# A change to a kernel

A Trainium2 kernel in raw Bass. Each change is traced through the code before it is run; then its result is given, and at the end why.

## The inputs

From the reference program:

~~~python
D_MODEL = 1024
BATCH = 1
SEQ = 128
DEPTH = 1
DEC_BATCH = 1
DEC_SEQ = 1024
PAST_LEN = 128
GRID_W = 64
CHUNK = 128
EPS = 1e-6
SSD_HEADS = 8
SSD_HEADDIM = 64
SSD_WIDTH = SSD_HEADS * SSD_HEADDIM
SSD_GROUPS = 2
SSD_STATE = 128
SSD_CONV = 5
XBC_DIM = SSD_WIDTH + 2 * SSD_GROUPS * SSD_STATE
RET_HEADS = 8
RET_KDIM = 64
RET_VDIM = 64
RET_QK_WIDTH = RET_HEADS * RET_KDIM
RET_V_WIDTH = RET_HEADS * RET_VDIM
ROPE_BASE = 10000.0
MIX_WIDTH = SSD_WIDTH + RET_V_WIDTH
PROJ_WIDTH = SSD_WIDTH + XBC_DIM + 2 * SSD_HEADS + 2 * RET_QK_WIDTH + 2 * RET_V_WIDTH
PEER_HEADS = 8
PEER_NKEYS = 128
PEER_EXPERTS = PEER_NKEYS * PEER_NKEYS
PEER_QDIM = 256
PEER_HALF = PEER_QDIM // 2
PEER_TOPK = 16
PEER_BLOCK = 128
kernel_name = 'hybrid_ssd_retention_peer_diffusion_step'
~~~

The reference program's inputs, by name, type and shape:

~~~text
x_prompt: float32 [1, 128, 1024]
x_sample: float32 [1, 1024, 1024]
state_ssd_fwd: float32 [1, 1, 8, 64, 128]
state_ssd_bwd: float32 [1, 1, 8, 64, 128]
state_ret_fwd: float32 [1, 1, 8, 64, 64]
state_ret_bwd: float32 [1, 1, 8, 64, 64]
c: float32 [1, 1024]
c_ctx: float32 [1024]
w_mod: float32 [1, 1024, 6144]
b_mod: float32 [1, 6144]
ln1_w: float32 [1, 1024]
w_in: float32 [1, 1024, 3600]
conv_w: float32 [1, 5, 1024]
conv_b: float32 [1, 1024]
dt_bias_f: float32 [1, 8]
dt_bias_b: float32 [1, 8]
a_log_f: float32 [1, 8]
a_log_b: float32 [1, 8]
d_skip: float32 [1, 8]
ssm_norm_w: float32 [1, 512]
ret_logit_f: float32 [1, 8]
ret_logit_b: float32 [1, 8]
ret_gn_w: float32 [1, 512]
ret_gn_b: float32 [1, 512]
w_out: float32 [1, 1024, 1024]
ln2_w: float32 [1, 1024]
peer_wq: float32 [1, 1024, 2048]
peer_keys: float32 [1, 8, 2, 128, 128]
peer_u: float32 [1, 16384, 1024]
peer_v: float32 [1, 16384, 1024]
lnf_w: float32 [1024]
~~~

## The kernel

This version passes the check below. Parts that the changes do not touch are left out, as marked.

~~~python
from contextlib import ExitStack
import numpy as np
import concourse.bass as bass
from concourse import mybir
F32 = mybir.dt.float32
F32R = mybir.dt.float32r
U32 = mybir.dt.uint32
BF16 = mybir.dt.bfloat16
ALU = mybir.AluOpType
ACT = mybir.ActivationFunctionType
AXX = mybir.AxisListType.X
UPTO = 99
P = 128
D = 1024
KD = D // P
NT = 9
T = NT * P
GT = 3
DENSE = NT - GT
TE = DENSE * P
HEADS = 8
HD = 64
W_ = HEADS * HD
# ... lines 24 to 28 left out
TW = 432
TC = 6 * TW
SBUF_END = 224 * 1024 - 32
CH0 = 3 * W_ + D + NT * 96 + W_
EPS = 1e-6
NKEY = 128
TOPK = 16
NSEL = HEADS * TOPK
NEG = -1e30
LOW = -3.0e38
NR = NT + 1
RSC = HD ** -0.5
class Chain:
    def __init__(self, eng, sem):
        self.eng, self.sem, self.base, self.n, self.per = eng, sem, 0, 0, None
    def step(self, n):
        if isinstance(n, int) and n == 0:
            self.n = 0
            return
        if self.per is None:
            self.per = self.n
        assert self.n == self.per
        self.base, self.n = n * self.per, 0
    def link(self, ins):
        ins.then_inc(self.sem, 1)
        self.n += 1
        self.eng.wait_ge(self.sem, self.base + self.n)
class Ctx:
    pass
def new_sem(nc, ctx, name, sems):
    sems.append(ctx.enter_context(nc.semaphore(name)))
    return sems[-1]
def clear_sems(nc, sems):
    nums = sorted(s.num for s in sems)
    with nc.Block() as block:
        @block.gpsimd
        def _(pool):
            first = nums[0]
            for a, b in zip(nums, nums[1:] + [None]):
                if b != a + 1:
                    pool.sem_clear(range(first, a + 1))
# ... lines 70 to 231 stand in the diff
    whole = ctx.enter_context(nc.sbuf_tensor(name, shape, F32))
    return whole, nc.alloc_sbuf_tensor_at(name + "_rest", shape, F32R, offset=off)
def project_in(nc, g):
    PAD = TAPS // 2
    WID = T + 4 * PAD
    LAT = P + 2 * PAD
    TG = 384
    NB = XBC // P
    NQ = 3
    NG = TC // TW
    with ExitStack() as ctx:
# ... lines 243 to 253 stand in the diff
        cw, cb = sb("cw", [P, NB, TAPS]), sb("cb", [P, NB])
        wt, wt_lo = zip(*(twin(nc, ctx, f"wt{i}", [P, KD, TW]) for i in range(2)))
        wt_hi = [sb(f"wt_hi{i}", [P, KD, TW], F32R) for i in range(2)]
        st = [sb(f"st{i}", [P, TW]) for i in range(NQ)]
        padded, chain_sem, chain_sem_v = sem("padded"), sem("chain"), sem("chainv")
        small, wx_loaded, wt_loaded = g.pi_small, g.pi_wx, g.pi_wt
        block_done, banks_free, pre_ready, pre_free = sem("block"), sem("banksfree"), sem("pre"), sem("prefree")
        conv_done, acc_free, silu_done = sem("conv"), sem("accfree"), sem("silu")
        cv_stored = [sem("cvst0"), sem("cvst1")]
        tile_done, tile_copied, group_done = sem("tile"), sem("tilecopied"), sem("group")
        st_stored = [sem(f"st{i}") for i in range(NQ)]
        wv, tv = (w.rearrange("(k p) n -> p k n", p=P) for w in (g.w_xbc, g.w_tok))
        wm, cb2 = [sb(f"wmr{i}", [P, D]) for i in range(2)], sb("cboth", [P, 2, D])
        col, bcol, lnc = sb("modcol", [P, 4, KD, 2]), sb("bmodcol", [P, 4, KD, 2]), sb("lnc2", [P, KD, 2])
# ... lines 268 to 274 stand in the diff
        ef, eb, mneg = (b[:, 0:HEADS * P].rearrange("p (h c) -> p h c", h=HEADS) for b in (pre[0], acc[0], cv[0]))
        x, cum = g.dt_x, g.cum
        dt_in, dt_ready, lnd_ready, mask_ready, x_ready, u_ready, w_ready, l_ready, a_ready = (
            sem(n) for n in ("dtin", "dt", "lnd", "mask", "x", "u", "w", "l", "a"))
        la_ready, sums_done, cum_ready, exps_done, seg_done, seg_exp = (
            sem(n) for n in ("la", "sums", "cum", "exps", "seg", "segexp"))
        sums = g.ps[3][:, 0:2 * 16 * NR]
        both_sums, all_sums = sums[:, 0:16 * NR], sums[:, 16 * NR:].rearrange("p (r c) -> p r c", r=NR)
        wx_hi_ready, wx_lo_ready, wt_hi_ready, wt_lo_ready = (sem(n) for n in ("wxhi", "wxlo", "wthi", "wtlo"))
        f = lambda ap: ap.bitcast(F32)
        ctx.callback(clear_sems, nc, sems)
        block = ctx.enter_context(nc.Block())
        @block.gpsimd
        def _(pool):
            for s in range(2):
                for a, b in ((0, PAD), (PAD + P, 3 * PAD + P), (WID - PAD, WID)):
# ... lines 291 to 298 stand in the diff
                for s in range(2):
                    pool.wait_ge(block_done, i * 2 + s + 1)
                    pool.dma_start(wx[s][:], wv[:, :, bass.ds(i * (2 * P) + (2 + s) * P, P)]).then_inc(wx_loaded[s], 16)
            for j in range(2, NG):
                pool.wait_ge(group_done, j - 1)
                pool.dma_start(wt[j % 2][:], tv[:, :, j * TW:(j + 1) * TW]).then_inc(wt_loaded[j % 2], 16)
        @block.sync
        def _(sp):
            for seq in range(2):
                sp.dma_start(cb2[:, seq], bcast_rows(g.c_rows[seq])).then_inc(mod_small, 16)
            sp.dma_start(bcol[:], g.b_mod_cols).then_inc(mod_small, 16)
            sp.dma_start(lnc[:], g.ln_cols[:, 1]).then_inc(mod_small, 16)
# ... lines 311 to 314 left out
            with sp.Fori(0, NB // 2) as i:
                for s in range(2):
                    sp.wait_ge(silu_done, i * 2 + s + 1)
                    sp.dma_start(g.xbc_d[bass.ds(i * (2 * P) + s * P, P), :], cv[s][:]).then_inc(cv_stored[s], 16)
            def load_mod(n):
                if n >= 2:
                    sp.wait_ge(mod_done, 2 * (n - 1))
                sp.dma_start(wm[n % 2][:], g.w_modT[n]).then_inc(wm_loaded[n % 2], 16)
# ... lines 323 to 325 left out
            for dst, src in ((x[:, NT, :], g.ret_logits), (bias, g.dt_biases), (alog, g.a_logs), (tri, g.tri_d),
                             (mneg, g.mneg_d.rearrange("p i (q c) -> p (i q) c", c=P))):
                sp.dma_start(dst, src).then_inc(dt_in, 16)
            for grp in range(NG):
# ... lines 330 to 336 left out
                for t in range(NT):
# ... lines 338 to 341 left out
                    if grp == NG - 1 and t == 5:
                        sp.wait_ge(mod_rows, 1)
                        for i, part in enumerate((2, 5)):
                            for seq in range(2):
                                sp.dma_start(g.mod_d[seq, part * D:(part + 1) * D].rearrange("(k p) -> k p", p=P),
                                             mrow[:, 2 * i + seq, :]).then_inc(mod_stored, 16)
# ... lines 348 to 350 left out
            for s in range(NQ):
                sp.wait_ge(st_stored[s], 16 * (NG * NT // NQ + 1))
        @block.tensor
        def _(pe):
            with pe.Fori(0, NB // 2) as i:
                for s in range(2):
                    pe.wait_ge(wx_lo_ready, i * 2 + s + 1)
# ... lines 358 to 364 stand in the diff
                                               start=(k == 0 and m == 0), stop=(k == KD - 1 and m == 2))
                    mm.then_inc(block_done, 1)
            pe.wait_ge(banks_free, NB + 1)
            def group(grp, s):
                pe.wait_ge(wt_lo_ready, grp + 1)
                for t in range(NT):
                    rows = slice(t * P, (t + 1) * P)
# ... lines 372 to 390 left out
                    if (grp, t) == (5, 2):
                        pe.wait_ge(mod_all, 1)
                        pe.wait_ge(seg_exp, 1)
                        for i, part in enumerate((0, 3)):
                            for seq in range(2):
                                mm = pe.transpose(g.ps[7][0:KD, (2 * i + seq) * P:(2 * i + seq + 1) * P], col[:, part, :, seq], g.ident[:])
                        mm.then_inc(mod_turned, 1)
                pe.wait_ge(tile_done, grp * NT + NT)
                pe.sem_inc(group_done, 1)
            for grp in range(NG):
                group(grp, grp % 2)
        @block.scalar
        def _(act):
            act.sem_inc(banks_free, 2)
            def split_x(n, s, i):
                act.wait_ge(wx_loaded[s], i * 16 + 16)
                act.activation(wx_hi[s][:], wx[s][:], ACT.Copy).then_inc(wx_hi_ready, 1)
# ... lines 408 to 418 stand in the diff
                act.wait_ge(block_done, n + 1)
                act.wait_ge(pre_free, n + 1)
                act.activation(pre[s][:, PAD:PAD + P], g.ps[3 * s][:, 0:P], ACT.Copy)
                act.activation(pre[s][:, 3 * PAD + P:3 * PAD + TG], g.ps[3 * s][:, P:TG], ACT.Copy)
                for q in range(1, T // TG):
                    z = act.activation(pre[s][:, 3 * PAD + q * TG:3 * PAD + (q + 1) * TG], g.ps[3 * s + q][:, 0:TG], ACT.Copy)
# ... lines 425 to 427 left out
            def silu(n, s, i):
                act.wait_ge(conv_done, n + 1)
                act.wait_ge(cv_stored[s], i * 16 + 16)
                act.activation(cv[s][:, 0:P], acc[s][:, 0:P], ACT.Silu, bias=cb[:, bass.ds(n, 1)]).then_inc(chain_sem, 1)
                act.activation(cv[s][:, P:T], acc[s][:, LAT:LAT + T - P], ACT.Silu, bias=cb[:, bass.ds(n, 1)]).then_inc(chain_sem, 1)
                act.wait_ge(chain_sem, n * 2 + 2)
                act.sem_inc(silu_done, 1)
# ... lines 435 to 445 left out
            def group(grp, tiles):
                for t in tiles:
# ... lines 448 to 451 left out
                    act.activation(st[t % NQ][:], g.ps[t % NQ][:, 0:TW], ACT.Copy).then_inc(tile_copied, 1)
                    decays(grp, t)
            def decays(grp, t):
# ... lines 455 to 459 left out
                if (grp, t) == (1, 6):
                    act.activation(g.mask[:].rearrange("p i c -> p (i c)"), mneg.rearrange("p h c -> p (h c)"), ACT.Copy)
                    act.activation(g.eye[:], g.ident[:], ACT.Copy).then_inc(mask_ready, 1)
# ... lines 463 to 482 left out
            act.wait_ge(mod_small, 64)
            act.activation(cb2[:], cb2[:], ACT.Silu).then_inc(mod_silu, 1)
# ... lines 485 to 489 left out
        def _(dve):
            dve.sem_inc(pre_free, 2)
            dve.sem_inc(acc_free, 2)
            def rest_x(n, s):
                dve.wait_ge(wx_hi_ready, n + 1)
                dve.tensor_tensor(wx_lo[s][:], wx[s][:], f(wx_hi[s][:]), ALU.subtract).then_inc(wx_lo_ready, 1)
# ... lines 496 to 507 stand in the diff
                dve.wait_ge(acc_free, n + 1)
                N = WID - 2 * PAD
                for tap in range(TAPS):
                    w = cw[:, bass.ds(n, 1), tap]
# ... lines 512 to 529 left out
            own = Chain(dve, mod_chain)
# ... lines 531 to 569 left out
            dve.wait_ge(mod_silu, 1)
            for j in range(2, 6):
                for n in range((j - 2) * KD, (j - 1) * KD):
# ... lines 573 to 575 left out
                    for seq, junk in enumerate((wx[0][:].rearrange("p k c -> p (k c)"), wm[n % 2][:])):
                        dve.tensor_tensor_reduce(junk, wm[n % 2][:], cb2[:, seq], 1.0, 0.0, ALU.mult, ALU.add,
                                                 col[:, n // KD, n % KD, seq:seq + 1]).then_inc(mod_done, 1)
# ... lines 579 to 594 left out
    mm = pe.matmul(bank[:], g.eye[:], g.mask[:, q // 2], start=True, stop=False, skip_group_check=True)
    for h in range(4):
        mm = pe.matmul(bank[:, h * P:(h + 1) * P], g.cum[:, r, 4 * q + h:4 * q + h + 1].broadcast_to([P, P]), g.ident[:],
                       start=False, stop=(h == 3), skip_group_check=True)
# ... lines 599 to 606 left out
def chunk_terms(nc, g):
    QK, V = slice(0, 2 * W_), 2 * W_
    with ExitStack() as ctx:
        sb = lambda n, s, d=F32: ctx.enter_context(nc.sbuf_tensor(n, s, d))
        sems = []
        sem = lambda n: new_sem(nc, ctx, f"ch_{n}", sems)
# ... lines 613 to 621 left out
        small, zeroed, loaded, latent_in = g.ch_small, sem("zeroed"), g.ch_loaded, sem("latent")
# ... lines 623 to 630 left out
        block = ctx.enter_context(nc.Block())
# ... lines 632 to 690 left out
        def _(pool):
            pool.memset(g.SB[:, 0, :], 0.0).then_inc(zeroed, 1)
            pool.memset(g.SBr[:, 0, :], 0.0).then_inc(zeroed, 1)
            pool.wait_ge(small, 32)
            for n in range(NT):
                t, s = ORDER[n], n % 2
                pool.wait_ge(loaded[n % 3], 32 * (n // 3 + 1))
                if n:
                    pool.wait_ge(fw_done, n)
                v = tk[n % 3][:, V:V + W_]
                pool.tensor_tensor(h8(vwb[:]), h8(v), heads_bcast(g.WD[:, NT, 8:16]), ALU.mult)
                pool.tensor_tensor(h8(vwf[:]), h8(v), heads_bcast(g.WD[:, NT, 0:8]), ALU.mult).then_inc(vw_ready, 1)
                pool.wait_ge(xB_ready, n + 1)
                pool.tensor_tensor(h8(xwf[:]), h8(xB[s][:, 0:W_]), row8(g.WD, t, 0), ALU.mult).then_inc(xwf_ready, 1)
                if n:
                    pool.wait_ge(y_ready, n)
                pool.tensor_tensor(ys[:], xB[s][:, 0:W_], skip[:], ALU.mult).then_inc(skip_ready, 1)
        @block.vector
        def _(dve):
            own = Chain(dve, chain)
            link = own.link
            dve.wait_ge(small, 32)
            def turn(n):
                t, s = ORDER[n], n % 2
                dve.wait_ge(loaded[n % 3], 32 * (n // 3 + 1))
                qk = tk[n % 3][:, QK]
                v4 = lambda ap, i: ap.rearrange("p (h f i c) -> p h f i c", f=2, i=2, c=16)[:, :, :, i, :]
                sin = rope[:, t, 64:96].rearrange("p (f c) -> p f c", f=2).unsqueeze(1).broadcast_to([P, 16, 2, 16])
                dve.tensor_tensor(rp[:].rearrange("p (h c) -> p h c", c=HD), qk.rearrange("p (h c) -> p h c", c=HD),
                                  rope[:, t, 0:64].unsqueeze(1).broadcast_to([P, 16, HD]), ALU.mult)
                dve.tensor_tensor(v4(rt[:], 0), v4(qk, 1), sin, ALU.mult)
                link(dve.tensor_tensor(v4(rt[:], 1), v4(qk, 0), sin, ALU.mult))
                if n >= 2:
                    dve.wait_ge(fw_done, n - 1)
                dve.tensor_tensor(v4(rot[s][:], 0), v4(rp[:], 0), v4(rt[:], 0), ALU.subtract)
                link(dve.tensor_tensor(v4(rot[s][:], 1), v4(rp[:], 1), v4(rt[:], 1), ALU.add))
                dve.sem_inc(rot_ready, 1)
# ... lines 728 to 769 left out
        def _(pe):
# ... lines 771 to 794 left out
            for n in range(NT):
# ... lines 796 to 809 left out
                def states(xw, vw, x_bank, r_bank):
                    for gr in range(2):
                        cols = slice(gr * 256, (gr + 1) * 256)
                        pe.matmul(g.ps[x_bank][:, cols], xB[s][:, W_ + gr * P:W_ + (gr + 1) * P], xw[:, cols], start=True, stop=True)
                    for h in range(HEADS):
                        cols = slice(h * HD, (h + 1) * HD)
# ... lines 816 to 825 left out
                for h in range(HEADS):
                    cols = slice(h * HD, (h + 1) * HD)
                    mm = pe.matmul(g.ps[2][:, cols], dec[:, h, :], xB[s][:, cols], start=True, stop=True)
                mm.then_inc(y_done, 1)
                for h in range(HEADS):
                    cols = slice(h * HD, (h + 1) * HD)
                    mm = pe.matmul(g.ps[3][:, cols], Mr[:, h, :], tk[n % 3][:, V + h * HD:V + (h + 1) * HD], start=True, stop=True)
                mm.then_inc(r_done, 1)
def mix_tokens(nc, g):
    with ExitStack() as ctx:
        sb = lambda n, s, d=F32: ctx.enter_context(nc.sbuf_tensor(n, s, d))
        pair = lambda n, s: [sb(f"{n}{i}", s) for i in range(2)]
        sems = []
        sem = lambda n: new_sem(nc, ctx, f"mx_{n}", sems)
# ... lines 840 to 845 left out
        t1, sq, scaled, scaledr = (sb(n, [P, W_]) for n in ("t1", "sq", "scaled", "scaledr"))
# ... lines 847 to 853 left out
        xn = gained[:].rearrange("p k c -> p (k c)")
        gn_in, nw_in, wo_in, g1_in, latent_in = sem("gnin"), sem("nwin"), sem("woin"), sem("g1in"), sem("latent")
        rs_ready, xn_ready, turned, tile_ready, last_root, last_ms = sem("rs"), sem("xn"), sem("turned"), sem("tile"), sem("lroot"), sem("lms")
        loaded, x_loaded, x_stored = [sem("ld0"), sem("ld1")], [sem("xl0"), sem("xl1")], [sem("xs0"), sem("xs1")]
# ... lines 858 to 864 left out
        block = ctx.enter_context(nc.Block())
# ... lines 866 to 904 left out
        def _(pool):
            for n in range(NT):
                s, b = n % 2, 0 if n == 0 else n + 1
                if n >= 2:
                    pool.wait_ge(inter_done, n - 1)
                pool.tensor_copy(r_state(n)[:, :, 1, :], h8(g.SBr[:, b, :])).then_inc(sr_copied, 1)
                pool.wait_ge(gates_ready, n + 1)
                if n:
                    pool.wait_ge(ycat_ready, n)
                else:
                    pool.wait_ge(gn_in, 32)
                pool.tensor_tensor(gwg[:], gw[:], gate[s][:, 1, :], ALU.mult)
                pool.tensor_tensor(gbg[:], gb[:], gate[s][:, 1, :], ALU.mult).then_inc(scales_ready, 1)
        @block.scalar
        def _(act):
# ... lines 920 to 940 left out
            for n in range(NT):
                act.wait_ge(ms_ready, n + 1)
                cols = 10 if n >= 2 else 9
# ... lines 944 to 964 left out
        def _(dve):
            own = Chain(dve, chain)
# ... lines 967 to 984 left out
            def chain_of(n):
# ... lines 986 to 1013 left out
                cols = 10 if n >= 2 else 9
# ... lines 1015 to 1083 left out
            def turn(n, banks):
                pe.wait_ge(xn_ready, n + 1)
                for k in range(KD):
                    mm = pe.transpose(g.ps[banks + k // 4][:, (k % 4) * P:(k % 4 + 1) * P], gained[:, k, :], g.ident[:])
                mm.then_inc(turned, 1)
# ... lines 1089 to 1130 left out
        sb = lambda n, s, d=F32: ctx.enter_context(nc.sbuf_tensor(n, s, d))
        sems = []
        sem = lambda n: new_sem(nc, ctx, f"sl_{n}", sems)
# ... lines 1134 to 1141 left out
        keys_in, w_loaded = sem("keys"), [sem("w0"), sem("w1")]
        h_hi_ready, h_lo_ready, w_hi_ready, w_lo_ready = sem("hhi"), sem("hlo"), sem("whi"), sem("wlo")
        q_done, q_copied, s_done, s_copied, searched = sem("q"), sem("qc"), sem("s"), sem("sc"), sem("searched")
        turned, rows_copied, chain = sem("turned"), sem("rows"), sem("chain")
        ctx.callback(clear_sems, nc, sems)
        block = ctx.enter_context(nc.Block())
        halves = lambda j: (g.hT[:, j, 0:GT * P], g.hT[:, j, GT * P:T])
        @block.sync
        def _(sp):
            for j in range(2):
                sp.dma_start(w[j][:], g.wq_blocks[j]).then_inc(w_loaded[j], 16)
            sp.dma_start(keys, g.keys_T).then_inc(keys_in, 16)
            for j in range(2, NL):
                sp.wait_ge(q_done, 3 * (j - 1))
                sp.dma_start(w[j % 2][:], g.wq_blocks[j]).then_inc(w_loaded[j % 2], 16)
            for e in range(2):
                sp.dma_start(g.uw[e][:], g.u_T[e]).then_inc(g.u_loaded[e], 16)
# ... lines 1159 to 1194 left out
        def _(pool):
            for j in range(NL):
                pool.wait_ge(w_hi_ready, j + 1)
                pool.tensor_tensor(w_lo[j % 2][:], w[j % 2][:], f(w_hi[j % 2][:]), ALU.subtract).then_inc(w_lo_ready, 1)
            for e in range(2):
                pool.wait_ge(g.u_hi_ready, e + 1)
                pool.tensor_tensor(g.u_lo[e][:], g.uw[e][:], f(g.u_hi[e][:]), ALU.subtract).then_inc(g.u_lo_ready, 1)
        @block.vector
        def _(dve):
            own = Chain(dve, chain)
            for k in range(KD):
                few, many = halves(k)
                dve.wait_ge(h_hi_ready, k + 1)
                dve.tensor_tensor(hg_lo[:, k, :], few, f(hg_hi[:, k, :]), ALU.subtract)
                dve.tensor_tensor(g.h_lo[:, k, :], many, f(g.h_hi[:, k, :]), ALU.subtract).then_inc(h_lo_ready, 1)
            for j in range(NL - 1):
                dve.wait_ge(s_copied, 3 * j + 3)
                top_rounds(dve, own.link, pad, lambda t: sc[j % 2][:, t * P:(t + 1) * P], lambda t: g.best[:, t, j, :],
                           lambda t: g.place[:, t, j * TOPK:(j + 1) * TOPK], NT)
                dve.sem_inc(searched, 1)
# ... lines 1215 to 1260 left out
LEAD = 8
# ... lines 1262 to 1277 left out
def hidden_and_gates(nc, g):
# ... lines 1279 to 1281 left out
    with ExitStack() as ctx:
        sb = lambda n, s, d=F32: ctx.enter_context(nc.sbuf_tensor(n, s, d))
        sems = []
        sem = lambda n: new_sem(nc, ctx, f"hg_{n}", sems)
# ... lines 1286 to 1312 left out
        small, u_loaded, so_stored = sem("small"), g.u_loaded, psem("so")
        u_hi_ready, u_lo_ready, s_done, act_done = g.u_hi_ready, g.u_lo_ready, sem("s"), sem("act")
        u_lo_mid = sem("ulomid")
        top_ready, exp_done, sel_ready, turned, sel_copied = sem("top"), sem("exp"), sem("sel"), sem("turned"), sem("selc")
        hot_ready, pair_ready, prod, copied, g_stored = sem("hot"), sem("pair"), sem("prod"), sem("copied"), psem("gst")
        picked, row_loaded, dots_done, gelu_done, added = sem("picked"), g.hg_rows, sem("dots"), sem("gelu"), sem("added")
        chain = sem("chain")
# ... lines 1320 to 1322 left out
        block = ctx.enter_context(nc.Block())
# ... lines 1324 to 1417 left out
        def _(pool):
# ... lines 1419 to 1434 left out
            for e in range(NE):
                if e < H1:
                    turn = slots_between(U1, 6, H1 - 1, e)
                else:
                    turn = range(min(u_rows_by(e - 1) + (LEAD if e > H1 else 0), GT * NSEL), min(u_rows_by(e) + LEAD, GT * NSEL))
# ... lines 1440 to 1446 left out
        def _(dve):
            own = Chain(dve, chain)
# ... lines 1449 to 1461 left out
            def looked_up(t, s, values):
                link(dve.tensor_tensor(hit, hit, over_k(values), ALU.mult))
                src, dst = hit, part
                for n in (8, 4, 2):
                    link(dve.tensor_tensor(dst[:, 0:n], src[:, 0:2 * n:2], src[:, 1:2 * n:2], ALU.add))
                    src, dst = dst, src
# ... lines 1468 to 1524 left out
            def group(r):
# ... lines 1526 to 1604 left out
def outputs(nc, g):
    RING, BL, TP = 8, 4, 3
    NB, TR = NE // BL, DENSE - TP
    f = lambda ap: ap.bitcast(F32)
    with ExitStack() as ctx:
        sb = lambda n, s, d=F32: ctx.enter_context(nc.sbuf_tensor(n, s, d))
        sems = []
        sem = lambda n: new_sem(nc, ctx, f"ou_{n}", sems)
# ... lines 1613 to 1617 left out
        acc, g2, ss = sb("acc", [P, TR, D]), sb("g2", [P, D]), sb("fnss", [P, NT])
# ... lines 1619 to 1624 left out
        bank_done, bank_read, tile_done = sem("bank"), sem("read"), sem("tile")
        added, g2_in, first_in, dense_in, late_in, first_done = (sem(n) for n in ("added", "g2", "xq", "xd", "late", "qdone"))
        ms_ready, root_done, chain, fin, stored = (sem(n) for n in ("ms", "root", "chain", "fin", "st"))
        ctx.callback(clear_sems, nc, sems)
        block = ctx.enter_context(nc.Block())
# ... lines 1630 to 1656 left out
        def _(act):
# ... lines 1658 to 1663 left out
            def root(i):
                act.wait_ge(ms_ready, i + 1)
                act.activation(ss[:, 3 * i:3 * i + 3], ss[:, 3 * i:3 * i + 3], ACT.Sqrt).then_inc(root_done, 1)
# ... lines 1667 to 1677 left out
        def _(pool):
            pool.wait_ge(a_ready, BL + 1)
            for n in range(VO):
                m = V1 + n
                if n >= NU:
                    pool.wait_ge(added, n - NU + 1)
                pool.indirect_dma_start(rows[n % NU], None, g.v_rows, bass.IndirectOffsetOnAxis(ap=g.pick[m % GT][:, m // GT:m // GT + 1], axis=0)).then_inc(row_loaded[n % NU], 16)
            pool.wait_ge(added, VO)
            pool.dma_start(g2_first, bcast_rows(g.mod_d[0, 5 * D:6 * D])).then_inc(first_in, 16)
            for t in range(NT - 2):
                pool.dma_start(x[t], tile_rows(t)).then_inc(first_in if t < GT else dense_in, 16)
            pool.wait_ge(first_done, 1)
            pool.dma_start(x[NT - 2], tile_rows(NT - 2)).then_inc(late_in, 16)
            pool.dma_start(lnf, bcast_rows(g.lnf)).then_inc(late_in, 16)
            pool.wait_ge(first_done, 2)
            pool.dma_start(x[NT - 1], tile_rows(NT - 1)).then_inc(late_in, 16)
        @block.vector
        def _(dve):
            own = Chain(dve, chain)
# ... lines 1697 to 1750 left out
            def scale(i):
                dve.wait_ge(root_done, i + 1)
                own.link(dve.reciprocal(ss[:, 3 * i:3 * i + 3], ss[:, 3 * i:3 * i + 3]))
                for c in range(3 * i, 3 * i + 3):
                    t = FINISH[c]
                    dve.scalar_tensor_tensor(x[t], x[t], ss[:, c:c + 1], lnf, ALU.mult, ALU.mult).then_inc(fin, 1)
# ... lines 1757 to 1759 left out
            for j in range(NB - 1):
# ... lines 1761 to 1771 left out
                if j == NB - 3:
                    dve.sem_inc(ms_ready, 1)
# ... lines 1774 to 1779 left out
            dve.sem_inc(ms_ready, 1)
# ... lines 1781 to 1784 left out
            dve.sem_inc(ms_ready, 1)
# ... lines 1786 to 1829 left out
                last_kept(t)
                taken(NB - 1, 1, t)
def program(nc, g, ctx):
    sb = lambda n, s, d=F32: ctx.enter_context(nc.sbuf_tensor(n, s, d))
    lasting = []
    sem = lambda n: new_sem(nc, ctx, n, lasting)
    g.pi_small, g.pi_wx, g.pi_wt = sem("pi_small"), [sem(f"pi_wx{i}") for i in range(2)], [sem(f"pi_wt{i}") for i in range(2)]
    g.hg_rows, g.ou_rows = [sem(f"hg_row{i}") for i in range(16)], [sem(f"ou_row{i}") for i in range(NU)]
    g.ch_small, g.ch_loaded = sem("ch_small"), [sem(f"ch_ld{i}") for i in range(3)]
    g.u_loaded, g.u_hi_ready, g.u_lo_ready = [sem(f"hg_ul{i}") for i in range(2)], sem("hg_uhi"), sem("hg_ulo")
    ctx.callback(clear_sems, nc, lasting)
# ... lines 1841 to 1851 stand in the diff
        g.ch0_at = nc.sbuf_base + 4 * (KD * T + T + 4 * (TAPS // 2))
        top = lambda n, s, end, d=F32: nc.alloc_sbuf_tensor_at(n, s, d, offset=SBUF_END - 4 * end)
        g.cum, g.dt_x = top("cum", [P, NR, 16], 16 * NR), top("dt_x", [P, NR, 16], 2 * 16 * NR)
        g.mask, g.eye = top("mask", [P, 2, 4 * P], 32 * NR + D, F32R), top("eye", [P, P], 32 * NR + D + P, F32R)
        g.Dret = top("Dret", [P, HEADS, P], 32 * NR + 2 * D + P)
        flat = g.hT[:].rearrange("p k t -> p (k t)")
        ch0 = nc.alloc_sbuf_tensor_at("ch0", [P, CH0], F32, offset=g.ch0_at)
        xb4 = lambda ap: ap.rearrange("p (c t) -> p c t", c=KD)
        g.ch_tk = [ch0[:, 0:3 * W_]] + [flat[:, i * 3 * W_:(i + 1) * 3 * W_] for i in range(2)]
# ... lines 1861 to 1867 stand in the diff
            sb = lambda n, s, d=F32: masks.enter_context(nc.sbuf_tensor(n, s, d))
            sb("ch0_gap", [P, (g.ch0_at - nc.sbuf_base) // 4])
            sb("ch0_held", [P, CH0])
            chunk_terms(nc, g)
        mix_tokens(nc, g)
    with ExitStack() as peer:
# ... lines 1874 to 1880 left out
            g.h_hi, g.h_lo = sb("h_hi", [P, KD, TE], F32R), sb("h_lo", [P, KD, TE], F32R)
# ... lines 1882 to 1901 left out
def kernel(**inputs):
    import concourse.bacc as bacc
    from concourse.bass_utils import run_bass_kernel_spmd
    A = {k: np.asarray(v) for k, v in inputs.items()}
    f = np.ascontiguousarray
    rows = lambda a: f(np.broadcast_to(a, (P,) + a.shape))
    tok = np.arange(P)
# ... lines 1909 to 1919 stand in the diff
        "w_xbc": f(A["w_in"][0][:, 512:512 + XBC]),
        "w_tok": f(np.concatenate([A["w_in"][0][:, 512 + XBC:REST0], A["w_in"][0][:, 0:512], A["w_in"][0][:, REST0:],
                                   np.zeros((D, TC - (PROJ - XBC)), np.float32)], 1)),
        "conv_w_cols": f(A["conv_w"][0].reshape(TAPS, XBC // P, P).transpose(2, 1, 0)),
        "conv_b_cols": f(A["conv_b"][0].reshape(XBC // P, P).T),
        "dt_biases": rows(np.concatenate([A["dt_bias_f"][0], A["dt_bias_b"][0]])),
# ... lines 1926 to 1966 left out
    turn = lambda a: f(a.reshape(-1, HEADS, HD).transpose(1, 2, 0)[None, None])
    return (f(y[None, :P]), f(y[None, P:]), turn(r["ssd_f_out"]), turn(r["ssd_b_out"]), turn(r["ret_f_out"]), turn(r["ret_b_out"]))
~~~

## The check

Each version is built for the chip and then run in the instruction-level simulator with its race detector on. The run must end, and the outputs must be finite and agree with the reference within bounds. A version can fail by a data race, a semaphore race, a deadlock, NaN or inf, wrong values, a read of memory that it has not written, or a refusal by the build. The simulator fills memory that was never written with NaN and refuses most reads of bytes that still belong to an earlier tile.

## Change 1, to the kernel above

~~~diff
--- before.py
+++ after.py
@@ -70,162 +70,142 @@
                     first = b
 def bcast_rows(row, n=P):
     return bass.AP(tensor=row.tensor, offset=row.offset, ap=[[0, n]] + list(row.ap)[-1:])
-def modulation(nc, g):
-    GW = 512
-    NG = 2 * D // GW
+def front(nc, g):
+    Q, XN = 3, 3
     with ExitStack() as ctx:
         sb = lambda n, s, d=F32: ctx.enter_context(nc.sbuf_tensor(n, s, d))
         sems = []
-        sem = lambda n: new_sem(nc, ctx, n, sems)
-        cT, cs = sb("cT", [P, KD, 2]), sb("cs", [P, KD, 2])
-        wm = [sb(f"wm{i}", [P, KD, GW]) for i in range(NG)]
-        bm, row = sb("bmod", [2, 2 * D]), sb("modrow", [2, 2 * D])
-        lnc, junk = sb("lnc", [P, KD, 2]), sb("modjunk", [P, D])
-        small = sem("mod_small")
-        w_loaded, x_loaded = [sem(f"mod_w{i}") for i in range(NG)], [sem(f"mod_x{i}") for i in range(3)]
-        silu_done, group_done, row_done = sem("mod_silu"), sem("mod_group"), sem("mod_row")
-        cols_done, chain_sem, ms_ready, root_done = sem("mod_cols"), sem("mod_chain"), sem("mod_ms"), sem("mod_root")
-        wv = g.w_mod.rearrange("(k p) n -> p k n", p=P)
+        sem = lambda n: new_sem(nc, ctx, f"fr_{n}", sems)
+        sb("fr_gap", [P, (g.ch0_at - nc.sbuf_base) // 4])
+        sb("fr_wx", [P, 4 * D])
+        X, xn = sb("X0", [P, NT, D]), [sb(f"xn{i}", [P, D]) for i in range(XN)]
+        wm = [sb(f"wm{i}", [P, KD, 2 * P])[:] for i in range(KD - 1)] + [X[:, 0:2, :].rearrange("p a (k c) -> p (a k) c", c=2 * P)]
+        cT, cs, lnc = sb("cT", [P, KD, 2]), sb("cs", [P, KD, 2]), sb("lnc", [P, KD, 2])
+        bcol, col, junk, rs = sb("bcol0", [P, KD, 2, 2]), sb("col0", [P, KD, 2, 2]), sb("frjunk", [P, D]), sb("frrs", [P, 16])
+        x_loaded, w_loaded = [sem(f"x{i}") for i in range(NT)], [sem(f"w{i}") for i in range(KD)]
+        small, ident_in, silu_done, chain_sem, ms_ready, root_done = (sem(n) for n in ("small", "ident", "silu", "chain", "ms", "root"))
+        xn_ready, turned, copied, group_done, gain_ready, hi_ready, h_ready, wx_split = (
+            sem(n) for n in ("xn", "turned", "copied", "group", "gain", "hi", "h", "wx"))
+        f = lambda ap: ap.bitcast(F32)
+        halves = ((0, slice(0, P)), (1, slice(P, T)))
         ctx.callback(clear_sems, nc, sems)
         block = ctx.enter_context(nc.Block())
         @block.sync
         def _(sp):
-            for dst, src in ((cT[:], g.c_cols), (bm[:], g.b_mod2[:, 0:2 * D]), (lnc[:], g.ln_cols[:, 0]), (g.ident[:], g.ident_d)):
+            x = lambda t: sp.dma_start(X[:, t, :], g.x_all[t * P:(t + 1) * P, :]).then_inc(x_loaded[t], 16)
+            x(0)
+            x(1)
+            sp.dma_start(g.ident[:], g.ident_d).then_inc(ident_in, 16)
+            for t in range(2, NT):
+                x(t)
+            for dst, src in ((cT[:], g.c_cols), (bcol[:], g.b_mod0_cols), (lnc[:], g.ln_cols[:, 0])):
                 sp.dma_start(dst, src).then_inc(small, 16)
-            for n in range(NG):
-                sp.dma_start(wm[n][:], wv[:, :, n * GW:(n + 1) * GW]).then_inc(w_loaded[n], 16)
+            wx = lambda i: sp.dma_start(g.wx[i][0][:], g.w_xbc.rearrange("(k p) n -> p k n", p=P)[:, :, i * P:(i + 1) * P]).then_inc(g.pi_wx[i], 16)
+            wx(0)
+            for j in range(KD):
+                if j == KD - 1:
+                    sp.wait_ge(xn_ready, 2)
+                sp.dma_start(wm[j], g.w_mod[j]).then_inc(w_loaded[j], 16)
+            wx(1)
         @block.scalar
         def _(act):
-            xv = g.x_all.rearrange("(t p) d -> p t d", p=P)
-            for i in range(3):
-                act.dma_start(g.X[:, 3 * i:3 * i + 3], xv[:, 3 * i:3 * i + 3]).then_inc(x_loaded[i], 16)
-            act.wait_ge(small, 64)
+            def root(i):
+                act.wait_ge(ms_ready, i + 1)
+                act.activation(rs[:, Q * i:Q * i + Q], rs[:, Q * i:Q * i + Q], ACT.Sqrt).then_inc(root_done, 1)
+            def copy_out(t):
+                act.wait_ge(turned, t + 1)
+                for i in range(2):
+                    z = act.activation(g.hT[:, 4 * i:4 * i + 4, t * P:(t + 1) * P],
+                                       g.ps[2 * (t % Q) + i][:].rearrange("p (k c) -> p k c", k=4), ACT.Copy)
+                z.then_inc(copied, 1)
+            root(0)
+            root(1)
+            for t in range(3):
+                copy_out(t)
+            root(2)
+            for t in range(3, 6):
+                copy_out(t)
+            act.wait_ge(small, 48)
             act.activation(cs[:], cT[:], ACT.Silu).then_inc(silu_done, 1)
-            act.wait_ge(ms_ready, 1)
-            act.activation(g.rs0, g.rs0, ACT.Sqrt).then_inc(root_done, 1)
-        @block.tensor
-        def _(pe):
-            pe.wait_ge(silu_done, 1)
-            for n in range(NG):
-                pe.wait_ge(w_loaded[n], 16)
-                for k in range(KD):
-                    mm = pe.matmul(g.ps[n][0:2, :], cs[:, k, :], wm[n][:, k, :], start=(k == 0), stop=(k == KD - 1))
-                mm.then_inc(group_done, 1)
-            pe.wait_ge(row_done, NG)
-            for v in range(2):
-                for k in range(KD):
-                    c = (v * KD + k) * 2
-                    mm = pe.matmul(g.ps[NG][:, c:c + 2], row[0:2, v * D + k * P:v * D + (k + 1) * P],
-                                   g.ident[0:2, 0:2], start=True, stop=True)
-            mm.then_inc(cols_done, 1)
+            for t in range(6, NT):
+                copy_out(t)
+            act.wait_ge(g.pi_wx[0], 16)
+            act.activation(g.wx_hi[0][:], g.wx[0][0][:], ACT.Copy).then_inc(wx_split, 1)
+            act.wait_ge(copied, NT)
+            for k in range(KD):
+                act.wait_ge(gain_ready, k + 1)
+                for seq, cols in halves:
+                    z = act.activation(g.p_hi[:, k, cols], g.hT[:, k, cols], ACT.Identity, bias=col[:, k, 0, seq:seq + 1], scale=g.gain[:, 0, k, seq:seq + 1])
+                z.then_inc(hi_ready, 1)
+                act.wait_ge(hi_ready, k + 1)
+                for seq, cols in halves[1:]:
+                    act.activation(g.hT[:, k, cols], g.hT[:, k, cols], ACT.Identity, bias=col[:, k, 0, seq:seq + 1],
+                                   scale=g.gain[:, 0, k, seq:seq + 1]).then_inc(h_ready, 1)
         @block.vector
         def _(dve):
             own = Chain(dve, chain_sem)
-            for t in range(NT):
-                if t % 3 == 0:
-                    dve.wait_ge(x_loaded[t // 3], 16)
-                own.link(dve.tensor_tensor_reduce(junk[:], g.X[:, t, :], g.X[:, t, :], 1.0, 0.0, ALU.mult, ALU.add, g.rs0[:, t:t + 1]))
-            own.link(dve.tensor_scalar(g.rs0, g.rs0, 1.0 / D, EPS, ALU.mult, ALU.add))
-            dve.sem_inc(ms_ready, 1)
-            dve.wait_ge(small, 64)
-            for n in range(NG):
-                dve.wait_ge(group_done, n + 1)
-                cols = slice(n * GW, (n + 1) * GW)
-                dve.tensor_tensor(row[:, cols], g.ps[n][0:2, :], bm[:, cols], ALU.add).then_inc(row_done, 1)
-            dve.wait_ge(root_done, 1)
-            own.link(dve.reciprocal(g.rs0, g.rs0))
-            dve.wait_ge(cols_done, 1)
-            m = g.ps[NG][:, 0:2 * KD * 2].rearrange("p (v k s) -> p v k s", v=2, k=KD)
-            own.link(dve.tensor_copy(g.shift[:, 0], m[:, 0]))
-            own.link(dve.scalar_tensor_tensor(g.gain[:, 0], m[:, 1], 1.0, lnc[:], ALU.add, ALU.mult))
-def norm_transpose(nc, g, v):
-    with ExitStack() as ctx:
-        sb = lambda n, s, d=F32: ctx.enter_context(nc.sbuf_tensor(n, s, d))
-        sems = []
-        sem = lambda n: new_sem(nc, ctx, f"nt{v}_{n}", sems)
-        xn = [sb(f"xn{v}{i}", [P, D]) for i in range(2)]
-        junk = sb(f"ntjunk{v}", [P, D])
-        ss = sb(f"ntss{v}", [P, NT])
-        rs = g.rs0 if v == 0 else sb(f"ntrs{v}", [P, NT])[:]
-        chain_sem, ms_ready, root_done, rstd_ready = sem("chain"), sem("ms"), sem("root"), sem("rstd")
-        xn_ready, xn_free, turned, banks_free_a, banks_free_v = (
-            sem("xn"), sem("xnfree"), sem("turned"), sem("bfa"), sem("bfv"))
-        ctx.callback(clear_sems, nc, sems)
-        block = ctx.enter_context(nc.Block())
-        H = KD // 2
-        x_loaded = [sem(f"x{i}") for i in range(3)]
-        @block.sync
-        def _(sp):
-            if v == 1:
-                xv = g.x1_d.rearrange("(t p) d -> p t d", p=P)
-                for i in range(3):
-                    sp.dma_start(g.X[:, 3 * i:3 * i + 3], xv[:, 3 * i:3 * i + 3]).then_inc(x_loaded[i], 16)
-        def tiles(eng, body):
-            body(0, 0, 0)
-            with eng.Fori(0, (NT - 1) // 2) as i:
-                body(i * 2 + 1, 1, 1)
-                body(i * 2 + 2, 0, 1)
-        @block.scalar
-        def _(act):
-            act.sem_inc(banks_free_a, 2)
-            if v == 1:
-                act.wait_ge(ms_ready, 1)
-                act.activation(rs[:], ss[:], ACT.Sqrt).then_inc(root_done, 1)
-            def body(t, s, seq):
-                act.wait_ge(turned, t + 1)
-                for k in range(H):
-                    a = act.activation(g.hT[:, k, bass.ds(t * P, P)], g.ps[4 * s + k // 4][:, (k % 4) * P:(k % 4 + 1) * P],
-                                       ACT.Identity, bias=g.shift[:, v, k, seq:seq + 1], scale=g.gain[:, v, k, seq:seq + 1])
-                a.then_inc(banks_free_a, 1)
-            tiles(act, body)
-        @block.vector
-        def _(dve):
-            own = Chain(dve, chain_sem)
-            dve.sem_inc(banks_free_v, 2)
-            if v == 1:
-                for t in range(NT):
-                    if t % 3 == 0:
-                        dve.wait_ge(x_loaded[t // 3], 16)
-                    own.link(dve.tensor_tensor_reduce(junk[:], g.X[:, t, :], g.X[:, t, :], 1.0, 0.0, ALU.mult, ALU.add,
-                                                      ss[:, t:t + 1]))
-                own.link(dve.tensor_scalar(ss[:], ss[:], 1.0 / D, EPS, ALU.mult, ALU.add))
+            def sums(i):
+                for t in range(Q * i, Q * i + Q):
+                    dve.wait_ge(x_loaded[t], 16)
+                    own.link(dve.tensor_tensor_reduce(junk[:], X[:, t, :], X[:, t, :], 1.0, 0.0, ALU.mult, ALU.add, rs[:, t:t + 1]))
+                own.link(dve.tensor_scalar(rs[:, Q * i:Q * i + Q], rs[:, Q * i:Q * i + Q], 1.0 / D, EPS, ALU.mult, ALU.add))
                 dve.sem_inc(ms_ready, 1)
-                dve.wait_ge(root_done, 1)
-                own.link(dve.reciprocal(rs[:], rs[:]))
-            def scale(t, s):
-                dve.wait_ge(xn_free, t + 1)
-                dve.tensor_scalar(xn[s][:], g.X[:, t, :], rs[:, bass.ds(t, 1)], None, ALU.mult).then_inc(xn_ready, 1)
-            def evac(t, s, seq):
-                dve.wait_ge(turned, t + 1)
-                for k in range(H, KD):
-                    a = dve.tensor_scalar(g.hT[:, k, bass.ds(t * P, P)], g.ps[4 * s + k // 4][:, (k % 4) * P:(k % 4 + 1) * P],
-                                          g.gain[:, v, k, seq:seq + 1], g.shift[:, v, k, seq:seq + 1], ALU.mult, ALU.add)
-                a.then_inc(banks_free_v, 1)
-            scale(0, 0)
-            scale(1, 1)
-            evac(0, 0, 0)
-            with dve.Fori(0, (NT - 1) // 2 - 1) as i:
-                scale(i * 2 + 2, 0)
-                evac(i * 2 + 1, 1, 1)
-                scale(i * 2 + 3, 1)
-                evac(i * 2 + 2, 0, 1)
-            scale(NT - 1, 0)
-            evac(NT - 2, 1, 1)
-            evac(NT - 1, 0, 1)
+            def scaled(i):
+                dve.wait_ge(root_done, i + 1)
+                own.link(dve.reciprocal(rs[:, Q * i:Q * i + Q], rs[:, Q * i:Q * i + Q]))
+                for t in range(Q * i, Q * i + Q):
+                    if t >= XN:
+                        dve.wait_ge(turned, t - XN + 1)
+                    dve.tensor_scalar(xn[t % XN][:], X[:, t, :], rs[:, t:t + 1], None, ALU.mult).then_inc(xn_ready, 1)
+            sums(0)
+            sums(1)
+            scaled(0)
+            sums(2)
+            scaled(1)
+            scaled(2)
+            dve.wait_ge(wx_split, 1)
+            dve.tensor_tensor(g.wx[0][1][:], g.wx[0][0][:], f(g.wx_hi[0][:]), ALU.subtract)
+            dve.wait_ge(small, 48)
+            def gains(k):
+                dve.wait_ge(group_done, k + 1)
+                own.link(dve.tensor_tensor(col[:, k], g.ps[6][:, 4 * k:4 * k + 4].rearrange("p (v s) -> p v s", v=2), bcol[:, k], ALU.add))
+                own.link(dve.scalar_tensor_tensor(g.gain[:, 0, k], col[:, k, 1], 1.0, lnc[:, k], ALU.add, ALU.mult))
+                dve.sem_inc(gain_ready, 1)
+            def rest(k):
+                dve.wait_ge(hi_ready, k + 1)
+                own.link(dve.tensor_scalar(g.hT[:, k, 0:P], g.hT[:, k, 0:P], g.gain[:, 0, k, 0:1], col[:, k, 0, 0:1], ALU.mult, ALU.add))
+                dve.wait_ge(h_ready, k + 1)
+                dve.tensor_tensor(g.hT_lo[:, k, :], g.hT[:, k, :], f(g.p_hi[:, k, :]), ALU.subtract)
+            gains(0)
+            for k in range(KD):
+                if k + 1 < KD:
+                    gains(k + 1)
+                rest(k)
         @block.tensor
         def _(pe):
-            pe.sem_inc(xn_free, 2)
-            def body(t, s, seq):
+            def turn(t):
+                if t >= Q:
+                    pe.wait_ge(copied, t - Q + 1)
                 pe.wait_ge(xn_ready, t + 1)
-                pe.wait_ge(banks_free_a, t + 1)
-                pe.wait_ge(banks_free_v, t + 1)
                 for k in range(KD):
-                    mm = pe.transpose(g.ps[4 * s + k // 4][:, (k % 4) * P:(k % 4 + 1) * P], xn[s][:, k * P:(k + 1) * P],
-                                      g.ident[:])
+                    mm = pe.transpose(g.ps[2 * (t % Q) + k // 4][:, (k % 4) * P:(k % 4 + 1) * P], xn[t % XN][:, k * P:(k + 1) * P], g.ident[:])
                 mm.then_inc(turned, 1)
-                pe.wait_ge(turned, t + 1)
-                pe.sem_inc(xn_free, 1)
-            tiles(pe, body)
+            def vectors(j):
+                pe.wait_ge(w_loaded[j], 16)
+                for v in range(2):
+                    for k in range(KD):
+                        mm = pe.matmul(g.ps[6][:, 4 * j + 2 * v:4 * j + 2 * v + 2], wm[j][:, k, v * P:(v + 1) * P], cs[:, k, :],
+                                       start=(k == 0), stop=(k == KD - 1), skip_group_check=True)
+                mm.then_inc(group_done, 1)
+            pe.wait_ge(ident_in, 16)
+            for t in range(7):
+                turn(t)
+            pe.wait_ge(silu_done, 1)
+            vectors(0)
+            turn(7)
+            turn(8)
+            for j in range(1, KD):
+                vectors(j)
 def twin(nc, ctx, name, shape):
     off = nc.sbuf_base
     assert off % 32 == 0
@@ -243,11 +223,11 @@
         sb = lambda n, s, d=F32: ctx.enter_context(nc.sbuf_tensor(n, s, d))
         sems = []
         sem = lambda n: new_sem(nc, ctx, f"pi_{n}", sems)
-        h_hi = sb("pi_h_hi", [P, KD, T], F32R)
+        h_hi = g.p_hi
         pre = [sb("pre0", [P, WID])]
         assert nc.sbuf_base == g.ch0_at
-        wx, wx_lo = zip(*(twin(nc, ctx, f"wx{i}", [P, KD, P]) for i in range(2)))
-        wx_hi = [sb(f"wx_hi{i}", [P, KD, P], F32R) for i in range(2)]
+        sb("wx_held", [P, 4 * D])
+        (wx, wx_lo), wx_hi = zip(*g.wx), g.wx_hi
         pre.append(sb("pre1", [P, WID]))
         acc = [sb(f"acc{i}", [P, WID - 2 * PAD]) for i in range(2)]
         cv = [sb(f"cv{i}", [P, T]) for i in range(2)]
@@ -268,7 +248,6 @@
         mod_small, mod_silu, wm_loaded, mod_done, mod_all, mod_turned, mod_rows, mod_stored, mod_chain = (
             sem("msmall"), sem("msilu"), [sem("wm0"), sem("wm1")], sem("mdone"), sem("mall"), sem("mturned"), sem("mrows"), sem("mstored"), sem("mchain"))
         mrow = sb("mrow", [KD, 4, P])
-        h_hi_ready, h_lo_ready = sem("hhi"), sem("hlo")
         u, w, l, c, m, la = (pre[1][:, i * 16 * NR:(i + 1) * 16 * NR].rearrange("p (r c) -> p r c", r=NR) for i in range(6))
         tri, bias, alog = acc[1][:, 0:3 * P].rearrange("p (i c) -> p i c", i=3), acc[1][:, 3 * P:3 * P + 16], acc[1][:, 3 * P + 16:3 * P + 32]
         lnd = acc[1][:, 3 * P + 32:3 * P + 32 + 16 * NT].rearrange("p (t c) -> p t c", t=NT)
@@ -291,8 +270,6 @@
                     pool.memset(pre[s][:, a:b], 0.0).then_inc(padded, 1)
             pool.dma_start(cw[:], g.conv_w_cols).then_inc(small, 16)
             pool.dma_start(cb[:], g.conv_b_cols).then_inc(small, 16)
-            for s in range(2):
-                pool.dma_start(wx[s][:], wv[:, :, s * P:(s + 1) * P]).then_inc(wx_loaded[s], 16)
             for j in range(2):
                 pool.dma_start(wt[j][:], tv[:, :, j * TW:(j + 1) * TW]).then_inc(wt_loaded[j], 16)
             with pool.Fori(0, NB // 2 - 1) as i:
@@ -358,7 +335,6 @@
                     pe.wait_ge(banks_free, i * 2 + s + 1)
                     for q in range(T // TG):
                         cols = slice(q * TG, (q + 1) * TG)
-                        pe.wait_ge(h_lo_ready, q + 1)
                         for k in range(KD):
                             for m, (w, h) in enumerate(((wx_hi, h_hi), (wx_hi, g.hT_lo), (wx_lo, h_hi))):
                                 mm = pe.matmul(g.ps[3 * s + q][:, 0:TG], w[s][:, k, :], h[:, k, cols],
@@ -408,11 +384,8 @@
             def split_t(j):
                 act.wait_ge(wt_loaded[j % 2], (j // 2) * 16 + 16)
                 act.activation(wt_hi[j % 2][:], wt[j % 2][:], ACT.Copy).then_inc(wt_hi_ready, 1)
-            for q in range(T // TG):
-                cols = slice(q * TG, (q + 1) * TG)
-                act.activation(h_hi[:, :, cols], g.hT[:, :, cols], ACT.Copy).then_inc(h_hi_ready, 1)
-                if q < 2:
-                    split_x(q, q, 0)
+            act.sem_inc(wx_hi_ready, 1)
+            split_x(1, 1, 0)
             act.wait_ge(padded, 6)
             act.wait_ge(small, 32)
             def copy_in(n, s, i):
@@ -496,12 +469,8 @@
             def rest_t(j):
                 dve.wait_ge(wt_hi_ready, j + 1)
                 dve.tensor_tensor(wt_lo[j % 2][:], wt[j % 2][:], f(wt_hi[j % 2][:]), ALU.subtract).then_inc(wt_lo_ready, 1)
-            for q in range(T // TG):
-                cols = slice(q * TG, (q + 1) * TG)
-                dve.wait_ge(h_hi_ready, q + 1)
-                dve.tensor_tensor(g.hT_lo[:, :, cols], g.hT[:, :, cols], f(h_hi[:, :, cols]), ALU.subtract).then_inc(h_lo_ready, 1)
-                if q < 2:
-                    rest_x(q, q)
+            dve.sem_inc(wx_lo_ready, 1)
+            rest_x(1, 1)
             dve.wait_ge(small, 32)
             def conv(n, s):
                 dve.wait_ge(pre_ready, n + 1)
@@ -1841,11 +1810,7 @@
     g.ps = [ctx.enter_context(nc.psum_tensor(f"ps{i}", [P, 512], F32)) for i in range(8)]
     g.ident = sb("ident", [P, P])
     g.gain, g.shift = sb("gain", [P, 2, KD, 2]), sb("shift", [P, 2, KD, 2])
-    g.rs0 = sb("rs0", [P, 16])[:, 0:NT]
     g.hT, g.hT_lo = twin(nc, ctx, "hT", [P, KD, T])
-    with nc.sbuf_tensor("X0", [P, NT, D], F32) as g.X:
-        modulation(nc, g)
-        norm_transpose(nc, g, 0)
     with ExitStack() as mixer:
         sb = lambda n, s, d=F32: mixer.enter_context(nc.sbuf_tensor(n, s, d))
         g.DT, g.EC, g.WD, g.CD, g.NC = (sb(n, [P, NR, 16]) for n in ("DT", "EC", "WD", "CD", "NC"))
@@ -1861,7 +1826,12 @@
         g.ch_xb = [xb4(ch0[:, 3 * W_:3 * W_ + D])] + [xb4(flat[:, 6 * W_ + i * D:6 * W_ + (i + 1) * D]) for i in range(2)]
         g.ch_rope = ch0[:, 3 * W_ + D:3 * W_ + D + NT * 96].rearrange("p (t c) -> p t c", t=NT)
         g.ch_skip = ch0[:, 3 * W_ + D + NT * 96:CH0]
-        project_in(nc, g)
+        at = lambda n, i, d=F32: nc.alloc_sbuf_tensor_at(n, [P, KD, P], d, offset=g.ch0_at + 4 * D * i)
+        g.wx = [(at(f"wx{i}", i), at(f"wx{i}_rest", i, F32R)) for i in range(2)]
+        g.wx_hi = [at(f"wx_hi{i}", 2 + i, F32R) for i in range(2)]
+        with nc.sbuf_tensor("pi_h_hi", [P, KD, T], F32R) as g.p_hi:
+            front(nc, g)
+            project_in(nc, g)
         assert nc.sbuf_base + 4 * (2 * (NT + 1) * W_) <= g.ch0_at
         g.SB, g.SBr = sb("SB", [P, NT + 1, W_]), sb("SBr", [HD, NT + 1, W_])
         with ExitStack() as masks:
@@ -1909,11 +1879,11 @@
     arrays = {
         "x_all": f(np.concatenate([A["x_prompt"][0], A["x_sample"][0]], 0)),
         "c_cols": f(np.stack([A["c_ctx"], A["c"][0]], 1).reshape(KD, P, 2).transpose(1, 0, 2)),
-        "w_mod": f(A["w_mod"][0][:, 0:2 * D]),
+        "w_mod": f(A["w_mod"][0][:, 0:2 * D].reshape(KD, P, 2, KD, P).transpose(3, 1, 0, 2, 4).reshape(KD, P, KD, 2 * P)),
+        "b_mod0_cols": f(np.broadcast_to(A["b_mod"][0][:2 * D].reshape(2, KD, P).transpose(2, 1, 0)[..., None], (P, KD, 2, 2))),
         "w_modT": f(np.stack([A["w_mod"][0][:, i * D:(i + 1) * D].T for i in (2, 3, 4, 5)]).reshape(4 * KD, P, D)),
         "b_mod_cols": f(np.broadcast_to(A["b_mod"][0][2 * D:].reshape(4, KD, P).transpose(2, 0, 1)[..., None], (P, 4, KD, 2))),
         "c_rows": f(np.stack([A["c_ctx"], A["c"][0]])),
-        "b_mod2": f(np.broadcast_to(A["b_mod"][0], (2, 6 * D))),
         "ln_cols": f(np.broadcast_to(np.stack([A["ln1_w"][0], A["ln2_w"][0]]).reshape(2, KD, P).transpose(2, 0, 1)[..., None],
                                      (P, 2, KD, 2))),
         "ident_d": np.eye(P, dtype=np.float32),
~~~

### Trace

1. The hunks in order.
   - `modulation` and `norm_transpose` become `front`. New buffers are X0, xn x3, wm x7 plus a view of X0, col0, bcol0 and rs. It uses banks 0 to 6, the `fr_` semaphores and `g.pi_wx`, and writes `g.ident`, `g.hT`, `g.hT_lo`, `g.p_hi`, `g.gain`, `g.wx[0]`, `g.wx[1][0]` and `g.wx_hi[0]`.
   - `project_in` takes `h_hi`, `wx` and `wx_hi` from `g` and holds the 4*D range under `wx_held`.
   - `h_hi_ready` and `h_lo_ready` are removed.
   - The Pool loads of both `wx` blocks are removed.
   - The PE wait on `h_lo_ready` is removed.
   - ACT gets `sem_inc(wx_hi_ready, 1)` and `split_x(1, 1, 0)`.
   - DVE gets `sem_inc(wx_lo_ready, 1)` and `rest_x(1, 1)`.
   - `program` drops `rs0` and the X0 scope, places `g.wx` and `g.wx_hi` at `g.ch0_at`, and wraps both phases in `pi_h_hi`.
   - The host side re-blocks `w_mod`, adds `b_mod0_cols` and drops `b_mod2`.

2. Space in `front`, bytes per partition.
   - ident 512, gain and shift 256, hT 36864, five NR x 16 tensors 3200, p_hi 36864: 77696.
   - The gap is 4*(1152+8) = 4640, giving 82336. `fr_wx` 16384 gives 98720, X0 36864 gives 135584, and xn 12288 gives 147872.
   - wm 7*8192 = 57344 gives 205216. The junk 4096 gives 209312.
   - cT, cs, lnc and rs take 64 each and bcol and col 128 each, giving 209824.
   - That is below about 208 KiB, counting printed buffers only. It fits.

3. Addresses. Does `assert nc.sbuf_base == g.ch0_at` still hold? p_hi uses KD*T words and pre0 uses WID = T+8, which is the same sum as in `g.ch0_at`. `wx0`, `wx1`, `wx_hi0` and `wx_hi1` sit at 0, D, 2D and 3D words, inside `fr_wx` and then inside `wx_held`. X0 starts after 4*D. Closed.

4. Host layouts. `reshape(KD, P, 2, KD, P)` has axes (kin, p, v, kout, c), and `transpose(3, 1, 0, 2, 4)` gives (kout, p, kin, v, c). `wm[j][:, k, v * P:(v + 1) * P]` reads kin = k, half v and output block j. The matmul gives [128, 2] at column 4j+2v. The bias becomes (p, k, v, seq), matching `col[:, k]`. v=0 is the shift and v=1 the scale, as `col[:, k, 1]` plus 1.0 times `lnc` needs. The values are right.

5. Transposes and buffer turns.
   - xn: tile 3 waits for `turned >= 1`, tile 6 for 4 and tile 8 for 6, each releasing that slot's previous tile.
   - Banks: tile t uses 2*(t%3) and the next one. Tile 3 waits for `copied >= 1` and tile 8 for 6. ACT reads and PE writes stay in different banks.
   - rs: the sums are linked before `ms_ready`. `scaled(i)` waits for `root_done` i+1, and the reciprocal is linked before use.

6. Can the start order deadlock?
   - ACT: root 0, root 1, copies 0 to 2, root 2, copies 3 to 5, silu, copies 6 to 8.
   - DVE produces xn 0 to 2 after root 0, so turned reaches 3 and root 2 can follow. `scaled(1)` needs root 1 and `turned` up to 3.
   - PE turn(6) needs `copied >= 4` and xn 6, for which DVE needs `turned >= 4`. Silu then follows copy 5, so `vectors(0)` can start, and turns 7 and 8 feed the last copies.
   - DVE then waits for `wx_split`, which ACT gives after copy 8 and `pi_wx[0] >= 16`. SP issues that load before any wait.
   - There is no cycle.

7. `wm[7]` lies over X tiles 0 and 1. SP waits for `xn_ready >= 2`. Those increments are on the scaling of tiles 0 and 1, and the sums over them were linked earlier. The view's (a k) is 2*4 = 8 rows of 256. Closed.

8. `hT` and `hT_lo` share bytes. For block k, ACT reads raw hT into p_hi, waits for its own `hi_ready`, then rewrites columns P to T. DVE waits for `hi_ready` before rewriting columns 0 to P, links that, then waits for `h_ready` k+1 before writing `hT_lo`. All readers of the raw bytes are done by then. Block k+1 is disjoint. Closed.

9. The hand-over.
   - `wx(0)` and `wx(1)` put 16 on each `pi_wx`, replacing the removed Pool loads. `split_x(1, 1, 0)` waits for 16 on slot 1.
   - `rest_x(1, 1)` waits for `wx_hi_ready >= 2`, which is the sequencer increment plus the activation's. PE's first wait takes 1 from DVE's `sem_inc`, for a block already split in `front`.
   - The last `hT_lo` subtract has no increment and relies on the Block boundary. Old `evac(NT - 1, 0, 1)` crossed to ACT's next-block read with no printed wait on its last increment either. How the boundary is built is not printed, so no fault is rested on it.

10. Bank 6: what keeps PE's writes apart from DVE's reads? PE writes `g.ps[6][:, 4 * j + 2 * v:4 * j + 2 * v + 2]` for j = 0 to 7, and DVE reads `g.ps[6][:, 4 * k:4 * k + 4]`. The byte ranges differ when j != k, but all 32 columns lie in one bank, and both accesses cover all four quadrants.
   - DVE waits for `group_done >= k + 1`, so it reads finished columns.
   - In the other direction, `vectors(j)` has one wait, `pe.wait_ge(w_loaded[j], 16)`, a DMA semaphore. SP's only wait for those loads is `xn_ready >= 2`, long before any gain.
   - First trip: PE finishes `vectors(0)` and turns 7 and 8, then may enter `vectors(1)`. DVE reaches `gains(0)` only after `wx_split`, hence after `turned` 9. The read of columns 0 to 3 and the writes of columns 4 to 7 are unordered.
   - Middle trip: `gains(3)` needs `group_done >= 4`, and PE can already be in `vectors(4)`, writing columns 16 to 19.
   - Last trip: `gains(7)` waits for all eight groups, so only this read is safe.

11. Is that separation by columns enough? The Trainium skill's PSUM page says a TensorE write and a VectorE read of the same bank and quadrant at once raise `PSUM_COLLISION` even for disjoint columns, and that the guard must be by bank and quadrant. `skip_group_check=True` concerns accumulation groups and orders nothing. The bit clearing itself does no harm: each (j, v) group closes before the next `start`, and cleared bits leave the data.

12. Could timing hide it? DVE does `gains(k+1)` and then `rest(k)`, with full 1152-column work, while PE needs only sixteen two-column products per block and whatever loads have arrived. The overlap depends on load arrival, but no semaphore excludes it. The removed code used `g.ps[n]` per group and `g.ps[NG]` after `row_done`, so each read met a bank PE had left.

13. Weighing. Capacity, layouts, aliases, waits and the hand-over close. The one remaining fault is bank 6: `gains(0)` to `gains(6)` read it while later `vectors` may write it, with no wait back from DVE to PE. The forecast is a data race of the PSUM bank kind. The remaining doubt is whether the detector counts disjoint columns or the schedule keeps the accesses apart.

Verdict before the run: it fails with a data race (chance of passing: 37 in 100).

### Result

The version failed with a data race.

~~~text
PsumBankConflict: PSUM bank conflict (core 0): DVE READ(ps6) and the earlier PE WRITE(ps6) both use PSUM bank 6, partitions 0-31, and nothing orders them: the earlier instruction is PE instruction #103 and engine DVE is only synchronized with PE instructions through #88.
Prior Instruction I-445 :  PE Matmult out=[dt.float32@ps6_set+6:[[512, 128], [1, 2]]] in=[dt.float32@cs_set+12:[[16, 128], [1, 2]], dt.float32@wm1_set+1664:[[2048, 128], [1, 128]]] start_tensor_calc=False stop_tensor_calc=False tile_size=(128, 128) tile_position=(0, 0) 
Current Instruction I-235 : DVE TensorTensor wait:S[fr_group]>=1 out=[dt.float32@col0_set:[[32, 128], [1, 4]]] in=[dt.float32@ps6_set:[[512, 128], [1, 4]], dt.float32@bcol0_set:[[32, 128], [1, 4]]] op=AluOpType.add  update:S[fr_chain]++1
~~~

## Trying a fix

Step 10 found this. PE #103 writes `ps6` columns 6 and 7 with `wm1` in `vectors(1)`; DVE I-235 reads columns 0 to 3 in `gains(0)`, synchronized only through #88. A repair must keep later writes off the bank being read: alternate banks 6 and 7, with a wait before reuse.

~~~diff
--- before.py
+++ after.py
@@ -169,5 +169,5 @@
             def gains(k):
                 dve.wait_ge(group_done, k + 1)
-                own.link(dve.tensor_tensor(col[:, k], g.ps[6][:, 4 * k:4 * k + 4].rearrange("p (v s) -> p v s", v=2), bcol[:, k], ALU.add))
+                own.link(dve.tensor_tensor(col[:, k], g.ps[6 + k % 2][:, 4 * k:4 * k + 4].rearrange("p (v s) -> p v s", v=2), bcol[:, k], ALU.add))
                 own.link(dve.scalar_tensor_tensor(g.gain[:, 0, k], col[:, k, 1], 1.0, lnc[:, k], ALU.add, ALU.mult))
                 dve.sem_inc(gain_ready, 1)
@@ -193,7 +193,9 @@
             def vectors(j):
                 pe.wait_ge(w_loaded[j], 16)
+                if j >= 2:
+                    pe.wait_ge(gain_ready, j - 1)
                 for v in range(2):
                     for k in range(KD):
-                        mm = pe.matmul(g.ps[6][:, 4 * j + 2 * v:4 * j + 2 * v + 2], wm[j][:, k, v * P:(v + 1) * P], cs[:, k, :],
+                        mm = pe.matmul(g.ps[6 + j % 2][:, 4 * j + 2 * v:4 * j + 2 * v + 2], wm[j][:, k, v * P:(v + 1) * P], cs[:, k, :],
                                        start=(k == 0), stop=(k == KD - 1), skip_group_check=True)
                 mm.then_inc(group_done, 1)
~~~

While `gains(k)` reads one bank, `vectors(k + 1)` writes the other, and `vectors(k + 2)` waits for `gain_ready >= k + 1`, which follows the linked read. That wait needs from PE only the groups up to k and the turns, all of which PE issues before it, so no cycle arises. Bank 7 is otherwise unused in `front`, and no SBUF is added. The risk left is a second fault hidden behind this early stop, such as one in the hand-over to `project_in`. Chance of passing: 85 in 100.

The patched version stopped with an error in the simulator.

~~~text
RuntimeError: Attempt to update semaphore #101 pi_wx0 in software dma but it must start at 0 and instead its value is 16
~~~

### A second try, on top of the first

The bank race no longer shows; a second fault that it hid stops the run. `pi_wx0` is `g.pi_wx[0]`. In `front`, SP's `wx(0)` adds 16 to it through a hardware queue. In `project_in`, Pool's `pool.dma_start(wx[s][:], ...)` adds to the same semaphore through software descriptors, and that first software use finds 16 where 0 is required. `wx(1)` does the same to `g.pi_wx[1]`. The change set this off by moving the first loads from Pool to SP. A repair can keep each of these semaphores with software DMA from zero on. Issuing both early loads from Pool inside `front` does so and leaves every count alone; separate semaphores would also shift the `i * 16 + 16` waits, whose loop calls are left out. `pi_small` and `pi_wt` are printed with Pool loads only.

~~~diff
--- before.py
+++ after.py
@@ -101,10 +101,13 @@
             for dst, src in ((cT[:], g.c_cols), (bcol[:], g.b_mod0_cols), (lnc[:], g.ln_cols[:, 0])):
                 sp.dma_start(dst, src).then_inc(small, 16)
-            wx = lambda i: sp.dma_start(g.wx[i][0][:], g.w_xbc.rearrange("(k p) n -> p k n", p=P)[:, :, i * P:(i + 1) * P]).then_inc(g.pi_wx[i], 16)
-            wx(0)
             for j in range(KD):
                 if j == KD - 1:
                     sp.wait_ge(xn_ready, 2)
                 sp.dma_start(wm[j], g.w_mod[j]).then_inc(w_loaded[j], 16)
+        @block.gpsimd
+        def _(pool):
+            wx = lambda i: pool.dma_start(g.wx[i][0][:], g.w_xbc.rearrange("(k p) n -> p k n", p=P)[:, :, i * P:(i + 1) * P]).then_inc(g.pi_wx[i], 16)
+            wx(0)
+            pool.wait_ge(xn_ready, 2)
             wx(1)
         @block.scalar
~~~

Both semaphores now see only Pool DMAs, starting at 0, with 16 each before the loop in `project_in`, so the waits of ACT keep their counts. The targets lie in `fr_wx`, which nothing else in `front` uses, and Pool's wait on `xn_ready` needs no load of its own. The run stopped before the end of `project_in`, so a further fault in the hand-over or in the later reuse of the `wx` range could still show. Chance of passing: 80 in 100.

The patched version passed the check.

The passing run confirms both repairs together; the first patch alone was seen to pass the bank conflict and no more. The patched version was not run on a chip. The patch cures both faults. It gives up the place of `wx(1)` behind the last `wm` load, and PE waits for earlier gains from j = 2 on. The second forecast says of `fr_wx` "which nothing else in `front` uses"; in fact ACT and DVE split `g.wx[0]` there.

## Why change 1 failed

The deciding rule, which the message applies and the Trainium skill's PSUM page states, is that two engines are kept apart by bank and quadrant, not by column. The original kernel gave each group its own `g.ps[n]`. By that page a chip would be harmed if the accesses coincide: `PSUM_COLLISION`, with colliding reads mostly returning wrong data.

The second fault has its own rule, given by the second message: a semaphore that software DMA updates must stand at 0 at its first such update. The Trainium skill's DMA page likewise asks for a dedicated semaphore at 0. Before the change, Pool issued the first `wx` loads as well as those of its loop, so both `g.pi_wx` semaphores saw software DMA alone.

The trace in hindsight. The forecast of a data race was right. Step 10 decided it, with step 11 supplying the bank rule. The space total of step 2 recounts to 209824 bytes, and the turn waits of steps 5 and 6 hold. Step 9 left the Block boundary open as unprinted, and the verdict did not rest on it. The first result settles the doubt of step 13: the checker objects to disjoint columns of one bank, and the schedule does not order them.

Step 9 also took the loads from SP as a replacement for the Pool loads because the counts match. It did not ask which kind of DMA updates `g.pi_wx`, and the first try's run stopped there. So step 13 was wrong to close the hand-over and to call bank 6 the one remaining fault.

To carry over. When per-group PSUM results are packed into columns of one bank, on the same quadrants, and another engine reads each group as it finishes, look for a wait from the reader back to the next group's writer. Disjoint columns do not replace it. When a load moves to another issuing engine, check that every semaphore which software DMA updates still stands at 0 at its first such update; equal counts are not enough.
